# A change to a kernel

A Trainium2 kernel in Tile. Each change is traced through the code before it is run; then its result is given, and at the end why.

## The inputs

From the reference program:

~~~python
D_MODEL = 1024
BATCH = 1
SEQ = 1024
DEPTH = 1
DEC_BATCH = 1
DEC_SEQ = 32
PAST_LEN = 2048
CHUNK = 64
A_HEADS = 16
A_KV_HEADS = 2
A_HEAD_DIM = 64
A_GROUP = A_HEADS // A_KV_HEADS
WINDOW = 128
WIN_CHUNKS = WINDOW // CHUNK
A_Q_W = A_HEADS * A_HEAD_DIM
A_KV_W = A_KV_HEADS * A_HEAD_DIM
NUM_BUCKETS = 32
MAX_DISTANCE = 128
B_HEADS = 8
B_KEY_DIM = 128
B_VAL_DIM = D_MODEL // B_HEADS
B_KEY_W = B_HEADS * B_KEY_DIM
B_VAL_W = B_HEADS * B_VAL_DIM
D_FF = 2816
CONV_W = 3
PLE_DIM = 256
EPS = 1e-6
NEG_INF = -1e30
_SPLIT_SIZES = (A_Q_W, A_KV_W, A_KV_W, B_KEY_W, B_KEY_W, B_VAL_W, B_VAL_W, D_MODEL, D_MODEL)
IN_COLS = sum(_SPLIT_SIZES)
SPLIT_POINTS = tuple(int(s) for s in np.cumsum(_SPLIT_SIZES)[:-1])
kernel_name = "hybrid_swa_hgrn2_convffn_stream_step"
_drawn_inputs = setup_inputs
def setup_inputs(seed: int = 0) -> dict:
    key = jax.random.key(seed)
    ks = jax.random.split(key, 32)
    f32 = jnp.float32
    def nrm(k, shape, scale):
        return jax.random.normal(k, shape, f32) * scale
    def gain(k, shape):
        return 1.0 + 0.05 * jax.random.normal(k, shape, f32)
    w_cache = min(WINDOW, PAST_LEN)
    return {
        "x_prompt": nrm(ks[0], (BATCH, SEQ, D_MODEL), 1.0),
        "x_sample": nrm(ks[1], (DEC_BATCH, DEC_SEQ, D_MODEL), 1.0),
        "cache_win_k": nrm(ks[2], (DEPTH, DEC_BATCH, w_cache, A_KV_HEADS, A_HEAD_DIM), 1.0),
        "cache_win_v": nrm(ks[3], (DEPTH, DEC_BATCH, w_cache, A_KV_HEADS, A_HEAD_DIM), 1.0),
        "state_hgrn": nrm(ks[4], (DEPTH, DEC_BATCH, B_HEADS, B_KEY_DIM, B_VAL_DIM), 0.5),
        "cache_ffn_conv": nrm(ks[5], (DEPTH, DEC_BATCH, CONV_W - 1, D_FF), 1.0),
        "p_prompt": nrm(ks[6], (DEPTH, BATCH, SEQ, PLE_DIM), 1.0),
        "p_sample": nrm(ks[7], (DEPTH, DEC_BATCH, DEC_SEQ, PLE_DIM), 1.0),
        "rel_bias_table": nrm(ks[8], (NUM_BUCKETS, A_HEADS), 0.5),
        "lb_logits": nrm(ks[9], (DEPTH + 1, B_KEY_W), 0.5),
        "g_pre_mix": gain(ks[10], (DEPTH, D_MODEL)),
        "w_in": nrm(ks[11], (DEPTH, D_MODEL, IN_COLS), D_MODEL ** -0.5),
        "attn_sinks": nrm(ks[12], (DEPTH, A_HEADS), 0.5),
        "g_hgrn_out": gain(ks[13], (DEPTH, B_VAL_DIM)),
        "w_br_a": nrm(ks[14], (DEPTH, A_Q_W, D_MODEL), A_Q_W ** -0.5),
        "w_br_b": nrm(ks[15], (DEPTH, B_VAL_W, D_MODEL), B_VAL_W ** -0.5),
        "w_out": nrm(ks[16], (DEPTH, D_MODEL, D_MODEL), D_MODEL ** -0.5),
        "g_post_mix": gain(ks[17], (DEPTH, D_MODEL)),
        "g_pre_ffn": gain(ks[18], (DEPTH, D_MODEL)),
        "w_up": nrm(ks[19], (DEPTH, D_MODEL, 2 * D_FF), D_MODEL ** -0.5),
        "w_conv": nrm(ks[20], (DEPTH, CONV_W, D_FF), CONV_W ** -0.5),
        "b_conv": nrm(ks[21], (DEPTH, D_FF), 0.02),
        "w_down": nrm(ks[22], (DEPTH, D_FF, D_MODEL), D_FF ** -0.5),
        "g_post_ffn": gain(ks[23], (DEPTH, D_MODEL)),
        "w_ple": nrm(ks[24], (DEPTH, PLE_DIM, D_MODEL), PLE_DIM ** -0.5),
        "w_ple_gate": nrm(ks[25], (DEPTH, D_MODEL, D_MODEL), D_MODEL ** -0.5),
    }
def setup_inputs(seed=0):
    import zlib
    import numpy as np
    out = dict(_drawn_inputs(seed))
    spreads = {}
    factors = {'attn_sinks': 8.0, 'b_conv': 4.99}
    for name, (base, spread) in spreads.items():
        noise = np.random.default_rng([zlib.crc32(name.encode()), seed]).standard_normal(out[name].shape)
        drawn = base * np.exp(spread * noise) if base else spread * noise
        out[name] = __import__('jax').numpy.asarray(drawn.astype(out[name].dtype))
    for name, factor in factors.items():
        out[name] = (out[name] * factor).astype(out[name].dtype)
    return out
~~~

## The kernel

This version passes the check below. Parts that the changes do not touch are left out, as marked.

~~~python
from contextlib import ExitStack
import numpy as np
import concourse.bass as bass
import concourse.tile as tile
from concourse import mybir
from concourse.masks import make_identity
from concourse._compat import with_exitstack
F32 = mybir.dt.float32
F32R = mybir.dt.float32r
I32 = mybir.dt.int32
AF = mybir.ActivationFunctionType
ALU = mybir.AluOpType
AX = mybir.AxisListType
P = 128
# ... lines 15 to 51 left out
):
# ... lines 53 to 55 left out
    wp = ctx.enter_context(tc.tile_pool(name="wp", bufs=1, side="left"))
    lctx = ExitStack()
    lp = lctx.enter_context(tc.tile_pool(name="lp", bufs=1, side="left"))
    dp = ctx.enter_context(tc.tile_pool(name="dp", bufs=1, space=bass.MemoryType.DRAM))
# ... lines 60 to 63 left out
    def right(name, bufs=1):
        return tc.tile_pool(name=name, bufs=bufs, side="right", reuse_waits="tile")
    dma, gdma = nc.sync.dma_start, nc.gpsimd.dma_start
    V, S, G, E = nc.vector, nc.scalar, nc.gpsimd, nc.tensor
# ... lines 68 to 89 left out
    rb_d = dp.tile([16, 24, 384], F32, name="rb_d")
# ... lines 91 to 137 left out
        raws.append(raw or wp.tile([P, kt, n], F32, tag="wr", name=nm("wr"), bufs=2))
# ... lines 139 to 167 left out
    def rsqrt(pool, out, v, n, bufs=2):
# ... lines 169 to 188 left out
    pp = pctx.enter_context(tc.tile_pool(name="pp", bufs=1, space=PSUM))
# ... lines 190 to 236 left out
    def norm_rows(rs, tiles, out):
        n, r = sum(m_ for _, m_ in tiles), max(m_ for _, m_ in tiles)
        t = tr_bank()
        for i, (c, m_) in enumerate(tiles):
            E.matmul(t[:, c:c + m_], rs[:r, i:i + 1].to_broadcast([r, P]), ident[:r, :m_],
# ... lines 242 to 248 left out
    with right("ap") as ap:
# ... lines 250 to 257 left out
                S.copy(K1[i][z, c:c + n], src[a])
                V.tensor_tensor(K2[i][a, c:c + n], src[a], K1[i][a, c:c + n].bitcast(F32),
                                op=ALU.subtract)
                V.tensor_copy(K2[i][z, c:c + n], K2[i][a, c:c + n].bitcast(F32))
        def k_spread(src, c, n):
            kh = lp.tile([P, GMAX], F32R, tag="gt", name=nm("kh"), bufs=2)
            kl = lp.tile([P, GMAX], F32R, tag="gt", name=nm("kl"), bufs=2)
            split(kh[:, :n], kl[:, :n], src)
            for i in range(2):
                a = slice(64 * i, 64 * i + 64)
                for z in (slice(0, 64), slice(64, 128)):
                    for K, part in ((K1, kh), (K2, kl)):
                        for q_, c_, o_, n_ in c:
                            q_(K[i][z, c_:c_ + n_].bitcast(F32), part[a, o_:o_ + n_].bitcast(F32))
        def v_parts(src, rows, n):
            s = src.rearrange("p (g d) -> p g d", g=2)
            S.copy(Vs[:rows, n, :, 0, :], s)
            V.tensor_tensor(Vs[:rows, n, :, 1, :], s, Vs[:rows, n, :, 0, :].bitcast(F32),
                            op=ALU.subtract)
        def flat(t):
            return t[0, 0].rearrange("t g d -> t (g d)")
        def k_out(g, b):
            o, n = GR[g]
            kt_ = ap.tile([P, GMAX], F32, tag="kt", name=nm("kt"), bufs=2)
            S.copy(kt_[:, :n], b[:, :n])
            if g < 2:
                k_spread(kt_[:, :n], ((dma, o, 0, n),), n)
                return
            k_spread(kt_[:, :n], ((dma, o, 0, 256), (gdma, 1152, SO, 32)), n)
            def rows(c, m_, dst):
                t = tr_bank()
                E.transpose(t[:m_, 0:P], kt_[:, c:c + m_], ident[:])
                kr = ap.tile([P, P], F32, tag="kr", name=nm("kr"), bufs=2)
                S.copy(kr[:m_], t[:m_, 0:P])
                dma(flat(dst), kr[:m_])
            for a in ((P, P, o_pk), (SO, 32, o_sk)):
                k_rows.append(lambda a=a: rows(*a))
        k_rows, v_rows = [], []
        def v_out(g, b):
            n = GR[g][1]
            tag, bufs = (("kt", 2), ("qa", 4), ("qb", 4))[g]
            vt = ap.tile([P, GMAX], F32, tag=tag, name=nm("vt"), bufs=bufs)
            S.copy(vt[:, :n], b[:, :n])
            def rows(i, c, m_, smp):
                t = tr_bank()
                E.transpose(t[:m_, 0:P], vt[:, c:c + m_], ident[:])
                v_parts(t[:m_, 0:P], m_, 9 if smp else 3 * g + i)
                if g == 2 and i > 0:
                    vr = ap.tile([P, P], F32, tag="kr", name=nm("vr"), bufs=2)
                    S.copy(vr[:m_], t[:m_, 0:P])
                    dma(flat(o_sv if smp else o_pv), vr[:m_])
            for i, tile_ in enumerate(token_tiles(g)):
                v_rows.append(lambda i=i, t=tile_: rows(i, *t))
        def cache_parts():
            ck = ap.tile([P, P], F32, tag="kr", name="ck", bufs=2)
            dma(ck[:], flat(cache_win_k))
            t = tr_bank()
            E.transpose(t[:, 0:P], ck[:], ident[:])
            kt_ = ap.tile([P, GMAX], F32, tag="kt", name="ckt", bufs=2)
            S.copy(kt_[:, 0:P], t[:, 0:P])
            k_parts(kt_[:, 0:P], 1024, P)
            cv_ = ap.tile([P, P], F32, tag="kr", name="cv", bufs=2)
            dma(cv_[:], flat(cache_win_v))
            v_parts(cv_[:], P, 8)
        actx = ExitStack()
        qs, biases, yas, probs = {}, {}, {}, {}
        def q_out(i):
            def out(g, b):
                n = GR[g][1]
                qa = ap.tile([P, 384], F32R, tag="qa", name=nm("qa"), bufs=4)
                qb = ap.tile([P, 384], F32R, tag="qb", name=nm("qb"), bufs=4)
                if g == 2:
                    G.memset(qa[:, n + 32:384].bitcast(F32), 0.0)
                S.mul(qa[0:64, :n], b[0:64, :n], -0.125)
                V.scalar_tensor_tensor(qa[64:128, :n], b[0:64, :n], -0.125, qa[0:64, :n].bitcast(F32),
                                       op0=ALU.mult, op1=ALU.subtract)
                S.mul(qb[64:128, :n], b[64:128, :n], -0.125)
                V.scalar_tensor_tensor(qb[0:64, :n], b[64:128, :n], -0.125,
                                       qb[64:128, :n].bitcast(F32), op0=ALU.mult, op1=ALU.subtract)
                if g == 2:
# ... lines 338 to 344 stand in the diff
                row = rb_d[2 * i + h]
                src = bass.AP(tensor=row.tensor, offset=row.offset + 127,
                              ap=[[368, 8], [383, 16], [1, 256]])
                dma(bias[:, h, :], src)
            G.memset(bias[0:64, :, 192:256], BIG)
            G.memset(bias[64:128, :, 0:64], BIG)
            biases[i] = bias
        def bias_load8(i):
            bias8 = aq.tile([64, 160], F32, tag="bias8", name=nm("bias8"), bufs=1)
            for h in range(2):
                row = rb_d[2 * i + h]
                src = bass.AP(tensor=row.tensor, offset=row.offset + 127,
                              ap=[[368, 2], [383, 16], [1, 160]])
                dma(bias8[32 * h:32 * h + 32, :], src)
            biases[i, 8] = bias8
            yas[i] = aq.tile([P, T], F32, tag="ya", name=nm("ya"), bufs=2)
        def span(j):
            if j == 8:
                return 32, 1024, 160, 0, ((8, 0, P), (9, P, 32))
            if j == 0:
                return P, 0, P, P, ((0, P, P),)
            return P, (j - 1) * P, 256, 0, ((j - 1, 0, P), (j, P, P))
        def scores8(i):
            s, q, kv, m_ = s_bank(), qs[i, 2][0], i // 4, 64
            E.matmul(s[:, 0:160], q[:, SO:SO + P], K1[kv][:, 1024:1184], start=True, stop=False)
            E.matmul(s[:, 0:160], q[:, SO:SO + P], K2[kv][:, 1024:1184], start=False, stop=True)
            st = aq.tile([P, 2, 2], F32, tag="st", name=nm("st"), bufs=4)
            mx, tot = st[:m_, 0, 0:1], st[:m_, 1, 0:1]
            G.tensor_copy(sc8[:m_, 160:161], nsink8[:m_, i:i + 1])
            V.tensor_tensor_reduce(out=sc8[:m_, 0:160], in0=s[:m_, 0:160], in1=biases[i, 8][:],
                                   scale=1.0, scalar=nsink8[:m_, i:i + 1], op0=ALU.add,
                                   op1=ALU.min, accum_out=mx)
            S.activation(sc8[:m_, 0:161], sc8[:m_, 0:161], AF.Exp, bias=mx, scale=-1.0,
                         accum_out=tot)
            V.reciprocal(tot, tot)
            V.tensor_scalar(sc8[:m_, 0:160], sc8[:m_, 0:160], tot, None, op0=ALU.mult)
        def scores(i, j):
            if j == 8:
                scores8(i)
                return
            m_, k0, nk, b0, tl = span(j)
            e_ = b0 + nk
            g, c = (2, SO) if j == 8 else (j // 3, (j % 3) * P)
            kv, bias = i // 4, biases[i]
            s = s_bank()
            for h, q in enumerate(qs[i, g]):
                o = s[:, h * 256 + b0:h * 256 + e_]
                E.matmul(o, q[:, c:c + P], K1[kv][:, k0:k0 + nk], start=True, stop=False)
                E.matmul(o, q[:, c:c + P], K2[kv][:, k0:k0 + nk], start=False, stop=True)
            sc = aq.tile([P, 2, 260], F32, tag="sc", name=nm("sc"), bufs=5)
            st = aq.tile([P, 2, 2], F32, tag="st", name=nm("st"), bufs=4)
            G.tensor_copy(sc[:m_, :, e_], nsink[:m_, 2 * i:2 * i + 2])
            for h in range(2):
                V.tensor_tensor_reduce(
                    out=sc[:m_, h, b0:e_], in0=s[:m_, h * 256 + b0:h * 256 + e_],
                    in1=bias[:m_, h, b0:e_], scale=1.0, scalar=nsink[:m_, 2 * i + h:2 * i + h + 1],
                    op0=ALU.add, op1=ALU.min, accum_out=st[:m_, 0, h:h + 1])
            for h in range(2):
                S.activation(sc[:m_, h, b0:e_ + 1], sc[:m_, h, b0:e_ + 1], AF.Exp,
                             bias=st[:m_, 0, h:h + 1], scale=-1.0, accum_out=st[:m_, 1, h:h + 1])
            V.reciprocal(st[:m_, 1, :], st[:m_, 1, :])
            for h in range(2):
                V.tensor_scalar(sc[:m_, h, b0:e_], sc[:m_, h, b0:e_], st[:m_, 1, h:h + 1], None,
                                op0=ALU.mult)
            probs[i, j] = sc
        def turn(i, j):
            m_, k0, nk, b0, tl = span(j)
            sc = probs.get((i, j))
            ph = aq.tile([P, 2, 2 * P], F32R, tag="ph", name=nm("ph"), bufs=4)
            pl = aq.tile([P, 2, 2 * P], F32R, tag="pl", name=nm("pl"), bufs=4)
            t = tr_bank()
            n = 2 * len(tl) * m_
            ph, pl = (x[:].rearrange("p a b -> p (a b)")[:, :n] for x in (ph, pl))
            if j == 8:
                for a in range(2):
                    E.transpose(t[:, a * P:(a + 1) * P], sc8[:, a * P:(a + 1) * P], ident[:])
                split(*(x.rearrange("p (a b) -> p a b", b=64) for x in (ph, pl)),
                      t[:, 0:2 * P].rearrange("p (a b) -> p a b", b=P)[:, :, :64])
            else:
                for a, (_, kc, _) in enumerate(tl):
# ... lines 425 to 469 left out
        def step(f, *a):
            with behind(E, V, S):
                f(*a)
        with tc.tile_pool(name="np", bufs=1, side="right", reuse_waits="tile") as np_:
            def load_tile(xt, g, n):
                t = np_.tile([P, D], F32, tag="x", name=nm("x"), bufs=8)
                rows = load_x(t, g, n, x_prompt, x_sample)
                xt.append((t, rows))
                if rows < P:
                    G.memset(t[32:64], 0.0)
                    G.memset(t[64:P], 0.0)
            def sums_tile(g):
                ss = np_.tile([P, 3], F32, tag="ss", name=nm("ss"), bufs=3)
# ... lines 483 to 485 left out
            def square(g, n):
                t, rows = xt[g][n]
                sq = np_.tile([P, D], mybir.dt.bfloat16, tag="sq", name=nm("sq"), bufs=1)
                S.activation(sq[:rows], t[:rows], AF.Square, accum_out=ss[g][:rows, n:n + 1])
            def root(g):
                v, y, t, r, q = (x[:] for x in (ss[g], *(
                    np_.tile([P, 3], F32, tag=f"n{i}", name=nm("n"), bufs=3) for i in range(4))))
                V.tensor_scalar(v, v, 1.0 / D, EPS, op0=ALU.mult, op1=ALU.add)
                S.activation(y, v, AF.Sqrt)
                V.reciprocal(y, y)
                V.scalar_tensor_tensor(t, y, -0.5, y, op0=ALU.mult, op1=ALU.mult)
                V.tensor_tensor(t, t, v, op=ALU.mult)
                V.scalar_tensor_tensor(r, t, 1.5, y, op0=ALU.add, op1=ALU.mult)
                V.tensor_tensor(q, v, r, op=ALU.mult)
                rs.append(r)
                roots.append(q)
            def scale(e, g, n, cols=slice(0, D)):
                t, rows = xt[g][n]
                z = t[:rows, cols]
                if e is S:
                    S.mul(z, z, rs[g][:rows, n:n + 1])
                else:
                    V.tensor_scalar(z, z, rs[g][:rows, n:n + 1], None, op0=ALU.mult)
            def root_rows(g):
                sr.append(np_.tile([P, GMAX], F32, tag="rb", name=nm("rb"), bufs=2))
                norm_rows(roots[g], row_tiles(g), sr[g][:, :GR[g][1]])
            def turn_(g, k, b):
                hb[g, k] = b
                for n, (t, rows) in enumerate(xt[g]):
                    E.transpose(b[:, n * P:(n + 1) * P], t[:, k * P:(k + 1) * P], ident[:])
            def h_part(g, k):
                split(La[g][k], Lb[g][k], hb[g, k][:, :GR[g][1]], g_pre[:, k:k + 1])
            def x_store(g, k):
                o, n_ = GR[g]
                xc = np_.tile([P, GMAX], F32, tag="xc", name=nm("xc"), bufs=4)
                V.tensor_tensor(xc[:, :n_], hb.pop((g, k))[:, :n_], sr[g][:, :n_], op=ALU.mult)
                dma(xt_d[:, k, o:o + n_], xc[:, :n_])
            def vector_rows():
                g0 = np_.tile([8, P], F32, name="g0rows")
                gdma(g0[:], g_pre_mix.rearrange("o (r p) -> (o r) p", p=P))
                gv = np_.tile([85, P], F32, name="gvrows")
                for r, a, n in ((0, g_post_mix, 8), (8, g_pre_ffn, 8), (16, g_post_ffn, 8),
                                (24, lb_logits, 16)):
                    gdma(gv[r:r + n], a.rearrange("o (r p) -> (o r) p", p=P))
                gdma(gv[40:41], g_hgrn_out)
                cv = np_.tile([88, P], F32, name="cvrows")
                gdma(cv[0:66], w_conv[0].rearrange("j (r p) -> (j r) p", p=P))
                gdma(cv[66:88], b_conv.rearrange("o (r p) -> (o r) p", p=P))
                gdma(gv[41:85], cache_ffn_conv[0, 0].rearrange("j (r p) -> (j r) p", p=P))
                gdma(tb[:], rel_bias_table)
                gdma(oh[:], buckets)
                return ((g0, 8, ((gvec[:, 0:8], 0, 8),)),
                        (gv, 85, ((gvec[:, 8:49], 0, 41), (cach[:], 41, 85))),
                        (cv, 88, ((cvec[:], 0, 88),)))
            def vectors(rows):
                for src, n, parts in rows:
                    b = tr_bank()
                    E.transpose(b[:, :n], src[:], ident[:n, :n])
                    for dst, lo, hi in parts:
                        V.tensor_copy(dst, b[:, lo:hi])
            def derived():
                l0, l1 = gvec[:, 32:40], gvec[:, 40:48]
                e = np_.tile([P, 2, 8], F32, name="lbe")
                m = np_.tile([P, 8], F32, name="lbm")
                V.tensor_tensor(m[:], l0, l1, op=ALU.max)
                V.tensor_tensor(e[:, 0, :], l0, m[:], op=ALU.subtract)
                V.tensor_tensor(e[:, 1, :], l1, m[:], op=ALU.subtract)
                S.activation(e[:], e[:], AF.Exp)
                V.tensor_tensor(m[:], e[:, 0, :], e[:, 1, :], op=ALU.add)
                V.reciprocal(m[:], m[:])
                V.tensor_tensor(m[:], e[:, 0, :], m[:], op=ALU.mult)
                V.tensor_scalar(c0[:], m[:], 0.5, 0.5, op0=ALU.mult, op1=ALU.add)
                V.tensor_scalar(c1[:], m[:], -0.5, 0.5, op0=ALU.mult, op1=ALU.add)
                V.tensor_scalar(mc1[:], m[:], 0.5, -0.5, op0=ALU.mult, op1=ALU.add)
                V.tensor_scalar(gph[:], g_post, 0.5, None, op0=ALU.mult)
                V.tensor_scalar(ghh[:], gvec[:, 48:49], 0.5, None, op0=ALU.mult)
                cm = np_.tile([P, P], F32, name="cm")
                G.memset(cm[:], -1.0)
                G.affine_select(out=cm[:], in_=cm[:], pattern=[[1, P]], compare_op=ALU.is_ge,
                                fill=0.0, base=0, channel_multiplier=-1)
                V.tensor_copy(cmask[:], cm[:])
                G.memset(Vs[:, 9].bitcast(F32), 0.0)
                gdma(nsink[:], attn_sinks.to_broadcast([P, 16]))
# ... lines 569 to 582 stand in the diff
                load_raw()
            for n in range(3):
                load_tile(xt[1], 1, n)
            load_raw(raw2)
            for n in range(2):
                load_tile(xt[2], 2, n)
            ss = [sums_tile(g) for g in range(3)]
            def warm(n, x=None):
                b = tr_bank()
                for i in range(n):
                    E.transpose(b[:, 0:P], (ident if x is None else x)[:, 0:P], ident[:])
            def weight():
                t = [wp.tile([P, KT, P], F32R, tag="wb", name=nm(s), bufs=8) for s in ("wh", "wl")]
                ready.append(tuple(t))
                ws.append(ready[-1])
                used[0] += 1
            def w_hi(i, z=slice(0, KT)):
                S.copy(ws[i][0][:, z], raws[i][:, z])
            def w_lo(i, z=slice(0, KT)):
                V.tensor_tensor(ws[i][1][:, z], raws[i][:, z], ws[i][0][:, z].bitcast(F32),
                                op=ALU.subtract)
            acc = {}
            def part(g, *ik):
                for i, k in ik:
                    if (g, i) not in acc:
                        acc[g, i] = mm_bank()
                    product(acc[g, i][:, :GR[g][1]], ws[i], ALL, La[g], Lb[g], KS[k:k + 1],
                            k == 0, k == KT - 1)
            def column(g, k, b):
                step(turn_, g, k, b)
                step(h_part, g, k)
            hs = {}
            def first_h(k):
                h = hs[k] = ap.tile([P, GMAX], F32, tag="qb", name=nm("h"), bufs=4)
                V.scalar_tensor_tensor(h[:], hb[0, k][:, :GMAX], g_pre[:, k:k + 1], sr[0][:],
                                       op0=ALU.mult, op1=ALU.mult)
                S.copy(La[0][k], h[:])
            def first_l(k):
                V.tensor_tensor(Lb[0][k], hs[k][:], La[0][k].bitcast(F32), op=ALU.subtract)
            def first_x(k):
                xc = np_.tile([P, GMAX], F32, tag="xc", name=nm("xc"), bufs=4)
                S.copy(xc[:], hb.pop((0, k))[:, :GMAX])
                dma(xt_d[:, k, 0:GMAX], xc[:])
            first = np_.tile([P, 1], F32, name="first")
            S.activation(first[:], ones[:], AF.Sqrt)
            with behind(V):
                warm(12)
            square(0, 0)
            step(square, 0, 1)
            step(vectors, rows[:1])
            step(square, 0, 2)
            xb = [mm_bank(), mm_bank(), s_bank(), s_bank(), o_bank()]
            for k in range(5):
                step(turn_, 0, k, xb[k])
            step(root, 0)
            for _ in range(3):
                weight()
            step(w_hi, 0)
            sr.append(np_.tile([P, GMAX], F32, tag="rb", name=nm("rb"), bufs=2))
            step(norm_rows, rs[0], row_tiles(0), sr[0][:])
            step(turn_, 0, 5, tr_bank())
            step(warm, 10)
            step(w_lo, 0)
            step(first_h, 0)
            step(first_h, 1)
            step(first_l, 0)
            step(part, 0, (0, 0))
            step(first_x, 0)
            step(first_h, 2)
            step(first_l, 1)
            step(part, 0, (0, 1))
            step(w_hi, 1)
            step(first_h, 3)
            step(first_l, 2)
            step(part, 0, (0, 2))
            step(w_lo, 1)
            step(first_x, 1)
            step(square, 1, 0)
            step(first_h, 4)
            step(first_l, 3)
            step(part, 0, (0, 3), (1, 0))
            step(turn_, 0, 6, tr_bank())
            step(first_x, 2)
            step(first_h, 5)
            step(first_l, 4)
            step(part, 0, (1, 1), (0, 4), (1, 2))
            step(turn_, 0, 7, s_bank())
            step(first_h, 6)
            step(first_l, 5)
            step(square, 1, 1)
            step(part, 0, (1, 3), (0, 5), (1, 4))
            step(first_h, 7)
            step(first_l, 6)
            step(w_hi, 2)
            step(part, 0, (0, 6), (1, 5))
            step(first_l, 7)
            step(first_x, 3)
            step(w_lo, 2)
            step(part, 0, (1, 6), (0, 7), (1, 7))
            step(square, 1, 2)
            step(first_x, 4)
            step(part, 0, *((2, k) for k in range(2)))
            load_tile(xt[2], 2, 2)
            step(root, 1)
            for e, n in ((S, 0), (V, 1), (V, 2)):
                step(scale, e, 1, n)
            step(part, 0, *((2, k) for k in range(2, 4)))
            step(first_x, 5)
            step(k_out, 0, acc[0, 0])
            step(turn_, 1, 0, s_bank())
            step(turn_, 1, 1, o_bank())
            step(part, 0, *((2, k) for k in range(4, 6)))
            step(h_part, 1, 0)
            step(h_part, 1, 1)
            step(first_x, 6)
            step(v_out, 0, acc[0, 1])
            step(root_rows, 1)
            step(part, 0, *((2, k) for k in range(6, 8)))
            step(first_x, 7)
            step(turn_, 1, 2, tr_bank())
            step(part, 1, (0, 0), (0, 1))
            step(q_out(0), 0, acc[0, 2])
            step(h_part, 1, 2)
            step(x_store, 1, 0)
            step(turn_, 1, 3, s_bank())
            load_raw()
            La.append(ltile("La", 2))
            Lb.append(ltile("Lb", 2))
            step(part, 1, (1, 0), (1, 1))
            step(h_part, 1, 3)
            step(x_store, 1, 1)
            step(turn_, 1, 4, s_bank())
            step(part, 1, (2, 0), (2, 1))
            for k in range(2, 8):
                if k < 6:
                    step(h_part, 1, k + 2)
                    step(x_store, 1, k)
                if k < 5:
                    step(turn_, 1, k + 3, (o_bank, tr_bank, tr_bank)[k - 2]())
                step(part, 1, *((i, k) for i in range(3)))
                if k < 5:
# ... lines 724 to 729 stand in the diff
                        step(scale, e, 2, n)
                if k == 6:
                    step(turn_, 2, 0, s_bank())
                    step(turn_, 2, 1, s_bank())
                    step(h_part, 2, 0)
                    step(h_part, 2, 1)
            step(root_rows, 2)
            for k in range(6, 8):
                step(x_store, 1, k)
            bk = (o_bank, tr_bank, tr_bank, s_bank, s_bank, o_bank)
            for k in range(8):
                if k < 6:
                    step(turn_, 2, k + 2, bk[k]())
# ... lines 743 to 749 stand in the diff
        bias_load(0)
        sc8 = aq.tile([P, 2 * P], F32, name="sc8")
        G.memset(sc8[:], 0.0)
        nsink8 = aq.tile([64, 8], F32, name="nsink8")
        for h in range(2):
            z = slice(32 * h, 32 * h + 32)
            G.tensor_copy(nsink8[z], nsink[z].rearrange("p (i h) -> p i h", h=2)[:, :, h])
        for b, out in zip(banks[1], outs):
            out(1, b)
        blocks, small = [(lambda w=w: w, 2, out) for w, out in zip(ws, outs)], {}
        for i in range(8):
            lo_ = 2 * len(blocks) if i else 0
            blocks += unit(gate_out(ta_d[i]))
            if i in GB_AT:
                blocks += unit(gate_out(tb_d[GB_AT.index(i)]))
            if i < 7:
                blocks += unit(q_out(i + 1))
            hi_ = 2 * len(blocks) - (6 if i == 7 else 0)
            if i == 0:
                rows_at = [lambda n=n: v_rows[n]() for n in range(9)] + [cache_parts]
                rows_at += [lambda n=n: k_rows[n]() for n in range(2)]
                for m, f in zip((0, 0, 1, *range(2, 20)), rows_at):
                    small.setdefault(m, []).append(lambda f=f: pinned(f, E))
                for m in (1, 3):
                    small.setdefault(m, []).append(lambda: pinned(load_next, S, V))
                small.setdefault(28, []).append(lambda: hi_on.__setitem__(0, "dve"))
            small.setdefault(lo_ + (4 if i < 7 else 0), []).insert(0, lambda i=i: bias_load8(i))
            if i < 7:
                small.setdefault(lo_ + 2, []).insert(0, lambda i=i: bias_load(i + 1))
            for m, k in {0: ((16, 0), (22, 1)), 3: ((4, 2), (12, 3))}.get(i, ()):
                small.setdefault(lo_ + m, []).append(lambda k=k: pinned(lambda: h_sums(k), V))
            for j in range(9):
                at = lo_ + (hi_ - lo_) * j // 9
                small.setdefault(at, []).append(lambda i=i, j=j: scores(i, j))
                small.setdefault(at + 3, []).append(lambda i=i, j=j: turn(i, j))
                if j % 2 or j == 8:
                    js = (8,) if j == 8 else (j - 1, j)
                    small.setdefault(at + 5, []).append(lambda i=i, js=js: values(i, js))
        stream(blocks, small)
        actx.close()
        hi_on[0] = "act"
    bctx = ExitStack()
    tp = bctx.enter_context(right("tp"))
    TH, TL = [], []
    for j in range(4):
        TH.append(tp.tile([P, 4, 384], F32R, name=f"TH{j}"))
        TL.append(tp.tile([P, 4, 384], F32R, name=f"TL{j}"))
        dma(TL[j][:].bitcast(F32), t_d[j][:])
    def t_split(j):
        for k in (0, 2):
            src = TL[j][:, k:k + 2, :].bitcast(F32)
            S.copy(TH[j][:, k:k + 2, :], src)
            V.tensor_tensor(TL[j][:, k:k + 2, :], src, TH[j][:, k:k + 2, :].bitcast(F32),
                            op=ALU.subtract)
    def rows4(t):
        return [t[:, k, :] for k in range(4)]
    SX = {0: (La[0][0:4], Lb[0][0:4]), 1: (rows4(TH[0]), rows4(TL[0])),
          2: (La[0][4:8], Lb[0][4:8]), 3: (rows4(TH[1]), rows4(TL[1])),
          4: (rows4(TH[2]), rows4(TL[2])), 6: (rows4(TH[3]), rows4(TL[3])),
          7: (La[1][4:8], Lb[1][4:8])}
    GX = {0: (La[2][0:4], Lb[2][0:4]), 2: (La[2][4:8], Lb[2][4:8]),
          5: (La[2][0:4], Lb[2][0:4]), 6: (La[2][4:8], Lb[2][4:8])}
    BU = []
    for h in range(8):
        BU += [(1280 + h * P, 2304 + h * P), (3328 + h * P, 4352 + h * P)]
    NB = len(BU)
    raw_b, ready_b, gens_b, n_b = {}, [], {}, [0]
    def b_raw(u):
        raw_b[u] = []
        for c in BU[u]:
            t = wp.tile([P, KT, P], F32, tag="wb" if u % 2 else "wr", name=nm("wu"),
                        bufs=8 if u % 2 else 2)
            dma(t[:], in_cols(c)[0])
            raw_b[u].append(t)
    def b_parts(u):
        f1, f2 = raw_b.pop(u)
        ss = wp.tile([P, KT, P], F32, tag="wb", name=nm("sa"), bufs=8)
        s1, s3 = ss[:, 0:4, :], ss[:, 4:8, :]
        a11, a12, a21, a22 = f1[:, 0:4, :], f1[:, 4:8, :], f2[:, 0:4, :], f2[:, 4:8, :]
        def parts(src):
# ... lines 830 to 834 left out
        V.tensor_tensor(s1, a21, a22, op=ALU.add)
        V.tensor_tensor(s3, a11, a21, op=ALU.add)
        V.tensor_tensor(a11, a11, s1, op=ALU.add)
# ... lines 838 to 841 left out
        V.tensor_tensor(a12, a12, a11, op=ALU.add)
# ... lines 843 to 869 left out
    with right("bp") as bp:
        def bt(tag, cols, bufs, dt=F32):
# ... lines 872 to 875 left out
        G.memset(resets[:], 1.0)
        G.memset(resets[:].rearrange("p (b c) -> p b c", c=64)[:, :, 0:1], 0.0)
        vk_s, am_s = (bp.tile([P, P], F32, name=nm("z")) for _ in range(2))
        for t in (vk_s, am_s):
            G.memset(t[:], 0.0)
        HD = [{} for _ in range(8)]
        ahead_b = 3
        def unit_pieces(u, f1_dest, f1, f2_dest, f2):
# ... lines 884 to 923 left out
            def g1a():
                c["G"] = bank(pb, "G", 1)
                cl("G", 0, True)()
            def g2a():
                c["G"] = bank(pb, "G", 1)
                cl("G", 5, True)()
            return [(st("X", 0, True), e0), (g1a, None), (st("Y", 1, True), e2),
                    (st("X", 2), lambda: f1(0, b("X"))), (cl("G", 2), lambda: f1(2, b("G", 288))),
                    (st("Y", 3), e5), (st("Z", 4, True), e6), (g2a, None), (st("Y", 6), e8),
                    (cl("G", 6), lambda: f2(2, b("G", 288))), (st("Z", 7), e10)]
# ... lines 934 to 979 left out
        def factors(h, g):
# ... lines 981 to 988 left out
            if g == 2:
                for t in (d1, d["tq", g]):
                    G.memset(t[:, n:GMAX], 0.0)
            c3 = cb_[:, :e_].rearrange("p (a b) -> p a b", b=64)
            V.tensor_tensor(d1[:, :e_].rearrange("p (a b) -> p a b", b=64), c3,
                            c3[:, :, 32:33].to_broadcast([P, 2 * nt, 64]), op=ALU.subtract)
# ... lines 995 to 998 left out
            V.tensor_tensor(c4[:, :, 1, :], c4[:, :, 1, :],
                            c4[:, :, 0, 63:64].to_broadcast([P, nt, 64]), op=ALU.add)
            q3 = qx[:, :nt * 192].rearrange("p (t c) -> p t c", c=192)
            t3 = tq[:, :e_].rearrange("p (t c) -> p t c", c=P)
            V.tensor_tensor(q3[:, :, P:192], c4[:, :, 1, :],
                            c4[:, :, 0, 32:33].to_broadcast([P, nt, 64]), op=ALU.subtract)
            c2 = cb_[:, :e_].rearrange("p (t c) -> p t c", c=P)
            V.tensor_tensor(ke[:, :e_].rearrange("p (t c) -> p t c", c=P),
                            c2[:, :, P - 1:P].to_broadcast([P, nt, P]), c2, op=ALU.subtract)
# ... lines 1008 to 1029 left out
        def k_turn(h, g):
# ... lines 1031 to 1034 left out
            for i, (c, m_, smp) in enumerate(token_tiles(g)):
                if smp:
                    G.tensor_copy(ke[:, c + m_:c + 2 * m_], d.pop("vt_s"))
# ... lines 1038 to 1041 left out
            if g == 2:
                S.copy(kk[:32, 2, :], t[:32, 2 * P:3 * P])
                S.copy(vk_s[:32], t[32:64, 2 * P:3 * P])
                G.memset(kk[32:64, 2, :], 0.0)
                G.memset(kk[64:P, 2, :], 0.0)
# ... lines 1047 to 1193 left out
    with right("mp") as mp:
# ... lines 1195 to 1203 left out
        lq = ctx.enter_context(
            tc.tile_pool(name="lq", bufs=1, side="left", reuse_waits="tile"))
        pt = ctx.enter_context(
            tc.tile_pool(name="pt", bufs=1, space=PSUM, reuse_waits="tile"))
        qctx = ExitStack()
        pq = qctx.enter_context(
            tc.tile_pool(name="pq", bufs=1, space=PSUM, reuse_waits="tile"))
# ... lines 1211 to 1325 left out
    def x1_sum(g, i):
# ... lines 1327 to 1329 left out
        V.tensor_tensor(zz, zz, rb.unsqueeze(1).to_broadcast([P, 4, H]), op=ALU.mult)
# ... lines 1331 to 1359 left out
        V.tensor_tensor(a, a, b, op=ALU.add)
# ... lines 1361 to 1366 left out
        at = where[p][j]
# ... lines 1368 to 1377 left out
        V.tensor_tensor(b11, b11, b12, op=ALU.subtract)
        V.tensor_tensor(b12, b12, b22, op=ALU.subtract)
        yield
        part(6, b22)
        V.tensor_tensor(b22, b22, b11, op=ALU.add)
# ... lines 1383 to 1385 left out
        V.tensor_tensor(b21, b21, b22, op=ALU.subtract)
# ... lines 1387 to 1422 left out
    def unit_parts(u, s1, place, out):
# ... lines 1424 to 1434 left out
        adder = V if u < 1 else G
# ... lines 1436 to 1449 left out
        return wp.tile([P, 2, 4, P], F32R, tag="wb", name=nm("wt"), bufs=8)
# ... lines 1451 to 1453 left out
        bufs = [page(lq, 6 + i, [P, 2, 2, 4, P], "pw") for i in range(2)]
# ... lines 1455 to 1554 left out
        V.tensor_tensor(a, a, b, op=ALU.subtract)
# ... lines 1556 to 1561 left out
    at(6, rows, 1, on=(E,))
    at(9, rows, 0, on=(E,))
# ... lines 1564 to 1567 left out
    at(15, op_part, 1, 0, b11, on=(S,))
    at(16, op_part, 1, 2, b21, on=(S,))
    at(18, minus, b11, b12)
    at(21, op_part, 1, 6, b22, on=(S,))
    at(21, minus, b12, b22)
    at(21, lambda: V.tensor_tensor(b22, b22, b11, op=ALU.add))
    at(23, op_part, 1, 1, b22, on=(S,))
    at(23, minus, b21, b22)
    at(25, op_part, 1, 3, b12, on=(S,))
# ... lines 1577 to 1624 left out
    def up_unit(u):
        X, Y, Z = (pf.tile([P, 2, 512], F32, tag="st", name=nm("st"), bufs=3) for _ in range(3))
        ab = fp.tile([P, 4 + T], F32, tag="ab", name=nm("ab"), bufs=2)
        G.memset(ab[:, 0:2], 0.0)
# ... lines 1629 to 1882 left out
~~~

## The check

Each version is built for the chip and then run in the instruction-level simulator with its race detector on. The run must end, and the outputs must be finite and agree with the reference within bounds. A version can fail by a data race, a semaphore race, a deadlock, NaN or inf, wrong values, a read of memory that it has not written, or a refusal by the build. The simulator fills memory that was never written with NaN and refuses most reads of bytes that still belong to an earlier tile. Tile gives a tile its slot at its first write; tiles of one tag take their slots in the order in which the code first writes them, while other ready work may be reordered; a deadlock over slots is found when the kernel is built.

## Change 1, to the kernel above

~~~diff
--- before.py
+++ after.py
@@ -338,7 +338,7 @@
                     G.tensor_copy(qa[:, n:n + 32], qb[:, SO:n].bitcast(F32))
                 qs[i, g] = (qa, qb)
             return out
-        nrb = ap.tile([16, 384], F32, name="nrb")
+        nrb = ap.tile([P, 384], F32, name="nrb")
         def bias_load(i):
             bias = aq.tile([P, 2, 256], F32, tag="bias", name=nm("bias"), bufs=2)
             for h in range(2):
@@ -569,14 +569,18 @@
                 V.tensor_scalar(nsink[:], nsink[:], -1.0, None, op0=ALU.mult)
             def bias_rows():
                 b = tr_bank()
-                E.matmul(b[:16, :384], tb[:], oh[:], start=True, stop=True)
-                V.tensor_scalar(nrb[:], b[:16, :384], -1.0, None, op0=ALU.mult)
-                dma(rb_d[:], nrb[:].unsqueeze(1).to_broadcast([16, 24, 384]))
+                E.matmul(b[:, :384], tb8[:], oh[:], start=True, stop=True)
+                V.tensor_scalar(nrb[:], b[:, :384], -1.0, None, op0=ALU.mult)
+                dma(rb_d.rearrange("h (r j) c -> (h r) j c", j=3),
+                    nrb[:].unsqueeze(1).to_broadcast([P, 3, 384]))
             outs = (k_out, v_out, q_out(0))
             xt, rs, roots, sr, hb, ws = ([], [], []), [], [], [], {}, []
             tb = np_.tile([32, 16], F32, name="tb")
+            tb8 = np_.tile([32, P], F32, name="tb8")
             oh = np_.tile([32, 384], F32, name="oh")
             rows = vector_rows()
+            G.tensor_copy(tb8[:].rearrange("p (h r) -> p h r", r=8),
+                          tb[:].unsqueeze(2).to_broadcast([32, 16, 8]))
             for n in range(3):
                 load_tile(xt[0], 0, n)
             for _ in range(2):
@@ -724,6 +728,8 @@
                     step(square, 2, k - 2)
                 if k == 3:
                     load_raw()
+                if k == 2:
+                    step(bias_rows)
                 if k == 5:
                     step(root, 2)
                     for e, n in ((S, 0), (V, 1), (S, 2)):
@@ -743,7 +749,6 @@
                     step(h_part, 2, k + 2)
                 step(x_store, 2, k)
             step(vectors, rows[1:])
-            step(bias_rows)
             step(derived)
             banks = [None, [acc[1, i] for i in range(3)]]
         aq = actx.enter_context(right("aq"))
~~~

### Trace

**Step 1. Hunks in order.**
- Hunk 1: `nrb` in `ap` grows from `[16, 384]` to `[P, 384]`.
- Hunk 2: `bias_rows` multiplies `tb8[:]` instead of `tb[:]`, fills 128 rows of a `tr_bank()` tile and of `nrb`, and writes `rb_d` through a rearranged view with a broadcast of 3 rather than 24. `tb8` `[32, P]` F32 is new in `np_`, filled by a new `G.tensor_copy`.
- Hunk 3: `step(bias_rows)` is added at `k == 2` of the group-1 loop.
- Hunk 4: the old `step(bias_rows)` after `step(vectors, rows[1:])` is removed.

**Step 2. Space.** `nrb` still takes 384 × 4 = 1536 bytes of each partition. Fewer partitions reserve the same bytes on all 128, so hunk 1 adds nothing. `tb8` adds 128 × 4 = 512 bytes per partition to `np_`. The pools below it are partly left out, so the total cannot be formed; the growth is small.

**Step 3. Who writes `tb8`, and from what?** `vector_rows()` issues `gdma(tb[:], rel_bias_table)` and `gdma(oh[:], buckets)`. The `G.tensor_copy` comes after `rows = vector_rows()`, so `tb` has a writer before its read, and Tile places the wait on the DMA. The output `"p (h r) -> p h r", r=8` covers columns 8h + r for h 0..15 and r 0..7, which is all 128. The input is `tb[:].unsqueeze(2)`, `[32,16,1]`, broadcast to `[32,16,8]`. So `tb8[:, 8h+r] = tb[:, h]`: columns 0 to 7 hold head 0, 64 to 71 head 8, 120 to 127 head 15. Both operands are SBUF at partition 0 and F32, so the Pool engine touches no PSUM. No byte of `tb8` stays unwritten.

**Step 4. The matmul.** `E.matmul(b[:, :384], tb8[:], oh[:], start=True, stop=True)` has K = 32, M = 128, N = 384. The output is 1536 bytes of a partition, within the 2 KiB bank that the Trainium skill gives as the limit for one matmul. A lone `start=True` group overwrites, so old `has_written` bits do not matter. Row 8h + r equals the old row h. `V.tensor_scalar(nrb[:], b[:, :384], ...)` has one PSUM input and an SBUF F32 output of the same shape: legal, and all 128 rows of `nrb` are written.

**Step 5. Does the DMA put the right rows in the right place?** `rb_d` is `[16, 24, 384]`, with strides 9216, 384 and 1. Splitting 24 as `(r j)` with j = 3 gives r = 8 with stride 1152. Merging `(h r)` needs 8 × 1152 = 9216, which is the stride of h, so one dimension of 128 with step 1152 results. Partition 0 fills head 0 copies 0 to 2; partition 7 fills head 0 copies 21 to 23; partition 8 starts head 1; partition 127 fills head 15 copies 21 to 23. All 384 rows are written once each, so no destination element repeats; only the source broadcasts, which the Trainium skill's DMA rules allow. The source keeps partitions in its leading dimension.

Is `rb_d.rearrange(...)` without `[:]` accepted? The printed code elsewhere indexes tiles before rearranging. The language describes `tensor.rearrange` on a tensor handle, and nothing printed refuses it for a DRAM tile. This is a residual doubt about the builder, not a finding.

**Step 6. Readers of `rb_d`.** `bias_load` reads from offset 127 with `[[368, 8], [383, 16], [1, 256]]`; the largest index is 127 + 2576 + 5745 + 255 = 8703, below 9216, inside one head. `bias_load8` reaches at most 127 + 368 + 5745 + 159 = 6399. The contents are identical to the old ones. `bias_load(0)` stands after the `np_` block, later in code than the new write, so the read-after-write dependency on `rb_d` points the same way as before. Issuing both on the sync queue would not order them; Tile's tracked dependency does.

**Step 7. Does the earlier `tr_bank()` close a slot cycle?** Its definition is left out, so the count is inferred from uses. At the moved call, in the `k == 2` trip, the order is `h_part(1,4)`, `x_store(1,2)`, `turn_(1,5, o_bank())`, `part`, `square(2,0)`, then `bias_rows`. The earlier `tr_bank()` tiles are those of `root_rows(1)`, read by `norm_rows`, and `turn_(1,2)`, whose last reader `x_store(1,2)` is already ahead in code. So no `tr_bank()` tile still needs a later reader at that point.

Next come `turn_(1,6, tr_bank())` at k = 3 and `turn_(1,7, tr_bank())` at k = 4. Could one of them be made to wait on a bank whose reader comes later? The bias bank has one matmul and one `V.tensor_scalar`, both ahead of them under `behind(E, V, S)`; its release needs nothing after it. If slots turned in strict rotation and `o_bank` shared the tag with three slots, `turn_(1,7)` would land on the bank of `turn_(1,5)`, not read out by `x_store(1,5)` until k = 5.

**Step 8. Testing that suspicion against the opening.** With the same sharing, the passing code takes warm, vectors, `xb[4]`, `norm_rows`, `turn_(0,5)`, then `step(warm, 10)`. Strict rotation over three would put that last warm on the bank of `xb[4]`, whose reader `first_x(4)` comes much later, after PE work behind the warm: it could not have been built. Tile's scheduler instead allocates from a free pool. Under that rule, live tiles at k = 4 are (1,5), (1,6) and (1,7), and the bias bank is already free, so the peak is unchanged. With `o_bank` separate, only (1,6) and (1,7) are live in `tr`. `root_rows(2)` later meets the same live set as before. The suspicion closes.

**Step 9. Neighbours.** Pool: the new copy waits only for the `tb` DMA, issued before it on that same queue; later work such as the memsets of `load_tile(xt[2], 2, 2)` is not needed by it. PE: the bias matmul waits on `tb8` and `oh`, neither of which depends on PE. Vector: the scale waits only on that matmul, and no Vector instruction behind it feeds it. The store waits on `nrb`, which lives in `ap` and outlives `np_`; `tb8` and `oh` have their last reader inside `np_`, before `aq` can reuse the bytes.

**Step 10. Removed call.** `derived` uses `gvec`, `nsink` and others, nothing from `bias_rows`. Only one call existed and one remains, so `nrb` and `rb_d` are each written once.

**Step 11. Weighing.** Indices, shapes, operands and writers agree, and no cycle or unordered access appears. The riskiest new access is the 128-row store into `rb_d`, closed by 8 × 1152 = 9216 in `"h (r j) c -> (h r) j c"`. What remains is the unseen bank helper, 512 bytes of space, and `.rearrange` on the tile itself. The forecast is a pass.

Verdict before the run: it passes the check (chance of passing: 84 in 100).

### Result

The version passed the check.

## Why change 1 passed

A near version deadlocked:

~~~text
DeadlockException: Deadlock detected!
Tile wr_181_1051 (needed by I-1052, InstDMACopy from kernel.py::139) is waiting for a slot of tag 'wr' of pool 'wp' (bufs=2); all of that tag's slots are held by wr_104_618, wr_89_549.
Tile tr_108_640 (needed by I-641, InstMatmult from kernel.py::572) is waiting for a slot of tag 'tr' of pool 'pp' (bufs=2); all of that tag's slots are held by tr_102_603, tr_106_625.
If the tiles on a line above must be live at the same time, raise bufs= for their tag or give some of them another tag.
  line 1885, in kernel: nc = build([(n, a.shape) for n, a in named.items()])
  line 1878, in build: with tile.TileContext(nc) as tc:
~~~

From that version to this one:

~~~diff
--- before.py
+++ after.py
@@ -729,5 +729,5 @@
                 if k == 3:
                     load_raw()
-                if k == 4:
+                if k == 2:
                     step(bias_rows)
                 if k == 5:
~~~

The place most exposed to a fault is the `tr_bank()` that `bias_rows` now takes in the middle of the group-1 loop. The line that keeps it safe is `if k == 2:`.

The message gives tag `tr` two slots. In the k = 2 trip `turn_` takes `o_bank`, the first entry of `(o_bank, tr_bank, tr_bank)[k - 2]()`. The `tr` tile of `turn_(1, 2)` has its last reader in that trip's `step(x_store, 1, k)`, before `step(bias_rows)`, so a slot comes free.

At k = 4 the trips k = 3 and k = 4 have put columns 6 and 7 of group 1 into both slots. Counting names confirms it: `tr_102`, then the `sq` tile 103, `wr_104`, the `xc` tile 105, `tr_106`, the `sq` tile 107, and `tr_108` for the bias matmul. Column 7 is still unread by `step(h_part, 1, k + 2)` at k = 5, and both columns by `x_store` after the loop.

Those readers come after the bias step in the code, `x_store` on Vector like the bias step's own `V.tensor_scalar`, and are likely held there by `with behind(E, V, S)`, whose body is not printed. So the matmul waits for readers that wait for it. The `wr` line is likely a consequence.

The deciding rule comes from the message: a new tile needs a free slot of its tag.

On a chip. No chip run of this version is shown, and a pass in the simulator leaves that open.

The trace in hindsight. Step 7 decided it: at k = 2 "no `tr_bank()` tile still needs a later reader", and the bias bank's "release needs nothing after it". Both hold, although its list of earlier tiles leaves out `turn_(0, 5)` and `turn_(0, 6)`, read out by `first_x` before the loop. 

Steps 7 and 8 rested on the left-out bank helpers; the near version's message gives `tr` two slots and fits `o_bank` being separate, the second case of step 8. The message thus rules out the supposition of three shared slots.

The pass settles the doubts about `rb_d.rearrange` without `[:]` and the 512 bytes. Recounted, 8703, 6399 and 8 × 1152 = 9216 are right.

To carry over. When a step that takes a PSUM bank is moved into a software-pipelined sequence, count the live tiles of that tag at the new place, and check that the holders' last readers are not ordered behind the moved step.
